# A change to a kernel

A Trainium2 kernel in Tile for eight cores. Each change is traced through the code before it is run; then its result is given, and at the end why.

## The inputs

From the reference program:

~~~python
D_MODEL = 1024
BATCH = 1
SEQ = 512
DEPTH = 2
DN_HEADS = 8
DN_HEAD_DIM = 128
DN_WIDTH = DN_HEADS * DN_HEAD_DIM
DN_CONV = 4
DN_CHUNK = 64
DA_HEADS = 12
DA_HEAD_DIM = 64
DA_WIDTH = DA_HEADS * DA_HEAD_DIM
DA_PATTERNS = ((128, 1), (512, 4), (2048, 16))
DA_BLOCK = 128
ALIBI_MAX_EXP = 8.0
D_FF = 2816
MACARON_WEIGHT = 0.5
NORM_EPS = 1e-6
N_ADA = 9
IN_SPLITS = (3 * DN_WIDTH, DN_WIDTH, DN_HEADS, DN_HEADS,
             DA_WIDTH, DA_WIDTH, DA_WIDTH, D_MODEL, D_MODEL)
IN_COLS = 3 * DN_WIDTH + DN_WIDTH + 2 * DN_HEADS + 3 * DA_WIDTH + 2 * D_MODEL
kernel_name = "hybrid_deltanet_dilated_attn_macaron_adaln"
_drawn_inputs = setup_float32
def setup_float32(seed: int = 0) -> dict:
    key = jax.random.key(0)
    ks = jax.random.split(key, 24)
    f32 = jnp.float32
    D = D_MODEL
    def nrm(k, shape, scale):
        return jax.random.normal(k, shape, f32) * scale
    x = nrm(ks[0], (BATCH, SEQ, D), 1.0)
    c = nrm(ks[1], (BATCH, D), 1.0)
    ada_w = nrm(ks[2], (DEPTH, D, N_ADA * D), 0.5 * D ** -0.5)
    ada_b = nrm(ks[3], (DEPTH, N_ADA * D), 0.02)
    ln_ffn1 = 1.0 + nrm(ks[4], (DEPTH, D), 0.02)
    ln_mix = 1.0 + nrm(ks[5], (DEPTH, D), 0.02)
    ln_ffn2 = 1.0 + nrm(ks[6], (DEPTH, D), 0.02)
    ffn1_wg = nrm(ks[7], (DEPTH, D, D_FF), D ** -0.5)
    ffn1_wu = nrm(ks[8], (DEPTH, D, D_FF), D ** -0.5)
    ffn1_wd = nrm(ks[9], (DEPTH, D_FF, D), D_FF ** -0.5)
    w_in = nrm(ks[10], (DEPTH, D, IN_COLS), D ** -0.5)
    conv_w = nrm(ks[11], (DEPTH, DN_CONV, 3 * DN_WIDTH), DN_CONV ** -0.5)
    a_log = jnp.log(jax.random.uniform(ks[12], (DEPTH, DN_HEADS), f32, 1.0, 16.0))
    dt = jnp.exp(jax.random.uniform(ks[13], (DEPTH, DN_HEADS), f32,
                                    math.log(1e-3), math.log(1e-1)))
    dt_bias = dt + jnp.log(-jnp.expm1(-dt))
    dn_norm = 1.0 + nrm(ks[14], (DEPTH, DN_HEAD_DIM), 0.02)
    w_a = nrm(ks[15], (DEPTH, DN_WIDTH, D), DN_WIDTH ** -0.5)
    w_b = nrm(ks[16], (DEPTH, DA_WIDTH, D), DA_WIDTH ** -0.5)
    w_o = nrm(ks[17], (DEPTH, D, D), D ** -0.5)
    ffn2_wg = nrm(ks[18], (DEPTH, D, D_FF), D ** -0.5)
    ffn2_wu = nrm(ks[19], (DEPTH, D, D_FF), D ** -0.5)
    ffn2_wd = nrm(ks[20], (DEPTH, D_FF, D), D_FF ** -0.5)
    final_norm = 1.0 + nrm(ks[21], (D,), 0.02)
    return {"x": x, "c": c, "ada_w": ada_w, "ada_b": ada_b,
            "ln_ffn1": ln_ffn1, "ln_mix": ln_mix, "ln_ffn2": ln_ffn2,
            "ffn1_wg": ffn1_wg, "ffn1_wu": ffn1_wu, "ffn1_wd": ffn1_wd,
            "w_in": w_in, "conv_w": conv_w, "a_log": a_log, "dt_bias": dt_bias,
            "dn_norm": dn_norm, "w_a": w_a, "w_b": w_b, "w_o": w_o,
            "ffn2_wg": ffn2_wg, "ffn2_wu": ffn2_wu, "ffn2_wd": ffn2_wd,
            "final_norm": final_norm}
def setup_float32(seed=0):
    import zlib
    import numpy as np
    out = dict(_drawn_inputs(seed))
    spreads = {}
    factors = {'ln_ffn1': 8.0, 'ln_mix': 8.0, 'ln_ffn2': 8.0, 'dn_norm': 8.0, 'final_norm': 2.75}
    for name, (base, spread) in spreads.items():
        noise = np.random.default_rng([zlib.crc32(name.encode()), seed]).standard_normal(out[name].shape)
        drawn = base * np.exp(spread * noise) if base else spread * noise
        out[name] = __import__('jax').numpy.asarray(drawn.astype(out[name].dtype))
    for name, factor in factors.items():
        out[name] = (out[name] * factor).astype(out[name].dtype)
    return out
def setup_inputs():
    return {k: jnp.asarray(v).astype(jnp.bfloat16) for k, v in setup_float32(0).items()}
~~~

## The kernel

This version passes the check below. Parts that the changes do not touch are left out, as marked.

~~~python
import ml_dtypes
import random
import numpy as np
from concourse import mybir, bass
BF = mybir.dt.bfloat16
F32 = mybir.dt.float32
HF = mybir.dt.float16
I32 = mybir.dt.int32
AF = mybir.ActivationFunctionType
ALU = mybir.AluOpType
AX = mybir.AxisListType
GROUPS = [list(range(8))]
CORES = ("core_a", "core_b", "hbm")
DEPTH = 2
SEARCH = 400
T = 256
NH = 2
TO = 32
EPS = 1e-6
RSQRT_MAGIC = 0x5F3759DF
L1_A, L1_B, L1_C = 0.11463525851192408, -3.5626643057106246, 8.61387020717565
RS_K, RS_B, RS_C = 4.997312533629441, -3.3343944204772953, 0.3755279533567447
LEVELS = (2, 4, 8, 16, 32, 64)
FT = ((0, 128), (128, 128), (256, 96))
def input_shard_spec():
    return {
        "ada_w": (None, None, CORES),
        "ffn1_wg": (None, None, CORES),
        "ffn1_wu": (None, None, CORES),
        "ffn1_wd": (None, CORES, None),
        "ffn2_wg": (None, None, CORES),
        "ffn2_wu": (None, None, CORES),
        "ffn2_wd": (None, CORES, None),
        "a_log": (None, CORES),
        "dt_bias": (None, CORES),
    }
def _const_f16():
    i = np.arange(128)[:, None]
    j = np.arange(128)[None, :]
    def lower(s):
        return (i // (2 * s) == j // (2 * s)) & ((i // s) % 2 == 1) & ((j // s) % 2 == 0)
    parts = [p.astype(np.float32) for p in ((i == j), (i <= j), (i > j))]
    parts.append(-lower(1).astype(np.float32))
    parts.append(-lower(1).T.astype(np.float32))
    for s in LEVELS:
        parts.append(-lower(s).T.astype(np.float32))
    return np.concatenate(parts, axis=1).astype(np.float16)
def _attn_bias():
    slopes = 2.0 ** (-8.0 * np.arange(1, 13) / 12.0)
    q = np.arange(128)[:, None]
    c = np.arange(512)[None, :]
    d = 384 + q - c
    mult = ((d >= 0) & (d <= 128)).astype(int) + ((d >= 0) & (d % 4 == 0)) + ((d >= 0) & (d % 16 == 0))
    lm = np.where(mult > 0, np.log(np.maximum(mult, 1)), -30000.0)
    out = np.zeros((8, 128, 2, 512), np.float32)
    for core in range(8):
        for s, h in enumerate((core, 8 + core // 2)):
            out[core, :, s, :] = (np.where(mult > 0, -slopes[h] * d, 0.0) + lm) * 8.0
    return out
class K:
    pass
TABLES = {AF.Tanh: (0, 1), AF.Silu: (1,), AF.Exp: (0,)}
TICK, TICK_PHASE = 3.4133, 8.7
LAT = {"PE": 0.2, "DVE": 0.13, "ACT": 0.16, "Pool": 0.15, "W": 2.0, "X": 0.37, "OUT": 0.0}
class Op:
    __slots__ = ("eng", "fn", "cost", "table", "preds", "succs", "prio", "start", "end", "est", "left", "xfer", "idx", "lead", "deg", "cols", "key")
def _span(ap):
    pat = ap.ap
    ps, pn = pat[0]
    off = ap.offset
    p0, c0 = (off // ps, off % ps) if ps else (0, off)
    c1 = c0 + sum((n - 1) * st for st, n in pat[1:]) + 1
    return (p0, p0 + pn, c0, c1)
class Program:
    def __init__(self):
        self.ops = []
        self.writes, self.reads, self.touch = {}, {}, {}
        self.pred = {}
        self.psum = set()
        self.avail = {}
        self.wops = []
        self.lead = 0.0
    def record(self, eng, fn, cost, outs, ins, table=None, xfer=0.0):
        o = Op()
        o.eng, o.fn, o.cost, o.table, o.xfer = eng, fn, cost, table, xfer
        o.preds, o.succs, o.prio, o.idx = {}, [], 0.0, len(self.ops)
        o.est, o.lead, o.cols = 0.0, self.lead, 0
        o.key = outs[0].tensor.name if outs else ""
        self.ops.append(o)
        def dep(j, raw):
            if j != o.idx:
                p = self.ops[j]
                lat = 0.0 if (p.eng == eng and (eng == "PE" or not raw)) else LAT[p.eng]
                if not raw:
                    lat = min(lat, 0.15)
                o.preds[j] = max(o.preds.get(j, 0.0), lat)
        def hit(x, y):
            return x[0] < y[1] and y[0] < x[1] and x[2] < y[3] and y[2] < x[3]
        for a in list(outs) + list(ins):
            n = a.tensor.name
            if n not in self.touch:
                self.touch[n] = []
                pr = self.pred.get(n)
                if pr is not None and eng != "W":
                    for j in self.touch.get(pr, ()):
                        dep(j, False)
        for a in ins:
            n, sp = a.tensor.name, _span(a)
            o.est = max(o.est, self.avail.get(n, 0.0))
            for j, q in self.writes.get(n, ()):
                if n in self.psum or hit(sp, q):
                    dep(j, True)
            if n in self.psum:
                for j, q in self.reads.get(n, ()):
                    if self.ops[j].eng != eng:
                        dep(j, True)
        for a in outs:
            n, sp = a.tensor.name, _span(a)
            for j, q in self.reads.get(n, ()):
                if n in self.psum or hit(sp, q):
                    dep(j, False)
            for j, q in self.writes.get(n, ()):
                if hit(sp, q) or (eng == "PE" and n in self.psum):
                    dep(j, False)
            if eng == "X":
                self.writes[n] = [w for w in self.writes.get(n, ()) if not hit(sp, w[1])]
                self.reads[n] = [w for w in self.reads.get(n, ()) if not hit(sp, w[1])]
        for a in ins:
            self.reads.setdefault(a.tensor.name, []).append((o.idx, _span(a)))
            self.touch[a.tensor.name].append(o.idx)
        for a in outs:
            self.writes.setdefault(a.tensor.name, []).append((o.idx, _span(a)))
            self.touch[a.tensor.name].append(o.idx)
        if eng == "W":
            self.wops.append((o, outs[0].tensor.name))
        return o
    def schedule(self):
        ops = self.ops
        for o, n in self.wops:
            pr = self.pred.get(n)
            if pr is not None:
                for j in self.touch.get(pr, ()):
                    if ops[j].eng != "W":
                        o.preds[j] = max(o.preds.get(j, 0.0), 0.2)
        for a, b in zip(self.wops, self.wops[1:]):
            b[0].preds.setdefault(a[0].idx, 0.0)
# ... lines 147 to 160 left out
        for j in reversed(order):
            o = ops[j]
            own = o.cost + (0.4 + o.xfer if o.eng == "X" else 0.0)
            o.prio = own + max([ops[k].prio + lat for k, lat in o.succs], default=0.0)
        best = None
# ... lines 166 to 175 left out
        m, pri, st = best
# ... lines 177 to 191 left out
    def backward(self, key):
        ops = self.ops
        left = [len(o.succs) for o in ops]
        est, tail, clk, ready = [0.0] * len(ops), [0.0] * len(ops), {}, {}
# ... lines 196 to 198 left out
        for _ in range(len(ops)):
# ... lines 200 to 208 left out
            o, t = ops[i], max(s0, est[i])
            x = o.eng == "X"
            clk[eng] = t + (o.xfer if x else o.cost)
            tail[i] = t + o.cost + (0.3 + o.xfer if x else 0.0)
            for j, lat in o.preds.items():
                est[j] = max(est[j], tail[i] + lat)
                left[j] -= 1
                if left[j] == 0:
                    ready.setdefault(ops[j].eng, []).append(j)
        return tail
    def simulate(self, pri):
# ... lines 220 to 223 left out
        end = [0.0] * len(ops)
        clk = {}
        xclk = 0.0
        table = None
        cols = {}
        ready = {}
        for o in ops:
            if o.deg == 0:
                ready.setdefault(o.eng, []).append(o.idx)
        for _ in range(len(ops)):
            s0, e = 1e9, None
            for g, lst in ready.items():
                if lst:
                    t = max(clk.get(g, 0.0), min([est[i] for i in lst]))
                    if t < s0:
                        s0, e = t, g
# ... lines 240 to 243 left out
            elif e == "ACT":
                i = max(cand, key=lambda i: pri[i] - (4.0 if ops[i].table and table not in ops[i].table else 0.0))
            elif e == "W":
                i = min(cand)
# ... lines 248 to 250 left out
            o = ops[i]
            st = max(s0, est[i])
            cost = o.cost
            if o.table and table not in o.table:
                table = o.table[0]
                cost += 1.28
            if e == "PE":
                k = int((st + TICK_PHASE) / TICK)
                if cols.get(k - 1, 0) < 3060:
                    rate = 0.000833
                elif cols.get(k - 2, 0) < 3060:
                    rate = 0.000417
                else:
                    rate = 0.000513
                cost = max(0.025, o.cols * rate)
                cols[k] = cols.get(k, 0) + o.cols
            start[i] = st
            if e == "X":
                clk[e] = st + cost
                xclk = max(st + cost + 0.3, xclk) + o.xfer
                end[i] = xclk
            else:
                clk[e] = end[i] = st + cost
            for k, lat in o.succs:
                est[k] = max(est[k], end[i] + lat)
                left[k] -= 1
                if left[k] == 0:
                    ready.setdefault(ops[k].eng, []).append(k)
        return max(end), start, end
    def issue(self, on_table):
        table = None
        for o in self.schedule():
            if o.table and table not in o.table:
                table = o.table[0]
                on_table(table)
            if o.fn is not None:
                o.fn()
class Eng:
    def __init__(self, raw, name, prog):
        self._raw, self._name, self._prog = raw, name, prog
    def __getattr__(self, op):
        fn = getattr(self._raw, op)
        name, prog = self._name, self._prog
        def call(*args, **kw):
# ... lines 295 to 298 left out
            elif aps:
                outs.append(aps.pop(0))
            if kw.get("accum_out") is not None:
                outs.append(kw["accum_out"])
            ins = aps + [v for k, v in kw.items() if k not in ("out", "accum_out") and hasattr(v, "free_size")]
            n = outs[0].free_size()
            table = None
            if name == "PE":
                cost = max(0.025, n * 0.00042)
            elif name == "DVE":
                slow = any(a.dtype not in (HF, BF) or a.tensor.name in prog.psum for a in ins[:2] + outs[:1])
                per = 1.05 if slow else (0.26 if op in ("tensor_scalar", "tensor_copy") else 0.52)
                cost = 0.065 + n * per / 1000.0
            elif name == "ACT":
                cost = 0.05 + n * 0.84 / 1000.0 + (0.18 if len(outs) > 1 else 0.0)
                f = [a for a in args if not hasattr(a, "free_size") and a in TABLES]
                table = TABLES[f[0]] if f else None
            else:
                cost = 0.1 + n * 2.0 / 1000.0
            o = prog.record(name, lambda: fn(*args, **kw), cost, outs, ins, table)
            if name == "PE":
                o.cols = n
        return call
class Pool:
    def __init__(self, raw, bufs, prog, psum=False):
        self.raw, self.bufs, self.prog, self.psum, self.hist = raw, bufs, prog, psum, {}
    def tile(self, shape, dt, name, tag=None):
        t = self.raw.tile(shape, dt, name=name, tag=tag or name)
        nm = t[:].tensor.name
        if self.psum:
            self.prog.psum.add(nm)
        lst = self.hist.setdefault(tag or name, [])
        if len(lst) >= self.bufs:
            self.prog.pred[nm] = lst[-self.bufs]
        lst.append(nm)
        return t
def kernel(tc, ins, outs):
# ... lines 336 to 353 left out
    ):
        cp, wp, sp, s1 = Pool(cp_raw, 1, prog), Pool(wp_raw, 1, prog), Pool(sp_raw, 2, prog), Pool(s1_raw, 1, prog)
        pm0, pm1 = Pool(pm0_raw, 2, prog, True), Pool(pm1_raw, 2, prog, True)
        po0, po1, pa0, pa1 = [Pool(p, 1, prog, True) for p in (po0_raw, po1_raw, pa0_raw, pa1_raw)]
        V, S, PE, G = Eng(nc.vector, "DVE", prog), Eng(nc.scalar, "ACT", prog), Eng(nc.tensor, "PE", prog), Eng(nc.gpsimd, "Pool", prog)
        SY, SR = nc.sync, nc.scalar
        pools = {"m0": pm0, "m1": pm1, "o0": po0, "o1": po1, "a0": pa0, "a1": pa1}
        def bank(key, dt=F32):
            return pools[key].tile([128, 512 if dt == F32 else 1024], dt, name=key + {F32: "f", BF: "b", HF: "h"}[dt], tag=key)
        idt = cp.tile([128, 128], HF, name="idt")
        cst = cp.tile([128, 10 * 128], HF, name="cst")
        csm = cp.tile([8, 128], BF, name="csm")
        sm = cp.tile([48, 128], BF, name="smalls")
        sm2 = cp.tile([34, 128], BF, name="smalls2")
        ada_rows = [cp.tile([72, 128], BF, name=f"adab{l}") for l in range(DEPTH)]
        ahd = cp.tile([1, 4], BF, name="ahd")
        xin = wp.tile([TO, NH, 1024], BF, name="xin", tag="wd2")
        abias = cp.tile([128, 2, 512], F32, name="abias")
        chain = []
        def wload(out, in_, eff=1.0):
            d = SY.dma_start(out=out, in_=in_)
            depth = 6 if len(chain) < 18 else 3
            if len(chain) >= depth:
                tc.add_manual_dep(d.ins, chain[-depth].ins.name, mybir.DependencyInfo(mybir.DependencyClass.Sync, mybir.DependencyReason.DATA), reason="throttle")
            chain.append(d)
            prog.record("W", None, out.nbytes() / 360e3 / eff * 1.1, [out], [])
# ... lines 380 to 382 left out
        def load_ada(l):
            t = wp.tile([128, 8, 1152], BF, name="ada", tag="ada")
            for k in range(8):
                wload(t[:, k, :], ins["ada_w"][l][k * 128 : (k + 1) * 128, :])
            ada_t[l] = t
# ... lines 388 to 392 left out
        fin_row, dn_row, cv_row = 48, 56, 58
        def load_ln():
            for i, nm in enumerate(("ln_ffn1", "ln_mix", "ln_ffn2")):
                SY.dma_start(out=sm[16 * i : 16 * i + 16, :], in_=ins[nm][:, :].rearrange("l (a p) -> (l a) p", p=128))
        def load_small():
            SY.dma_start(out=sm2[0:8, :], in_=ins["final_norm"][:].rearrange("(a p) -> a p", p=128))
            SY.dma_start(out=sm2[8:10, :], in_=ins["dn_norm"][:, :])
            SY.dma_start(out=sm2[10:34, :], in_=ins["conv_w"][:, :, :].rearrange("l j (f c) -> (l j f) c", f=3)[:, bass.ds(pid * 128, 128)])
            SY.dma_start(out=ada_rows[1][:], in_=ins["ada_b"][1].rearrange("(g p) -> g p", p=128))
            SY.dma_start(out=ahd[0:1, 0:2], in_=ins["a_log"][:, :].rearrange("l o -> o l"))
            SY.dma_start(out=ahd[0:1, 2:4], in_=ins["dt_bias"][:, :].rearrange("l o -> o l"))
            SY.dma_start(out=cst[:], in_=cst_dram[:, 128:1408])
        W = {}
        def load_ffn(l, n):
            wg = wp.tile([128, 8, 352], BF, name=f"wg{l}{n}", tag=f"wg{n}")
            wu = wp.tile([128, 8, 352], BF, name=f"wu{l}{n}", tag=f"wu{n}")
            wd = wp.tile([128, 3, 1024], BF, name=f"wd{l}{n}", tag=f"wd{n}")
# ... lines 410 to 418 left out
        def load_mix(l, mid=None):
            win = wp.tile([128, 8, 1024], BF, name=f"win{l}", tag="win")
            wv = wp.tile([128, 8, 130], BF, name=f"wv{l}", tag="wv")
            src = ins["w_in"][l]
            def cols(dst, off, n):
                s = src[:, bass.ds(off, n)].rearrange("(k p) c -> p k c", p=128)
                if n > 64:
                    wload(dst[:, 0:4, :], s[:, 0:4, :], 0.5)
                    wload(dst[:, 4:8, :], s[:, 4:8, :], 0.5)
                else:
                    wload(dst, s, 0.5)
# ... lines 430 to 433 left out
            cols(wv[:, :, 129:130], pid + 4104, 1)
            if mid is not None:
                mid()
            cols(win[:, :, 384:512], pid * 128 + 3072, 128)
# ... lines 438 to 445 left out
        def load_out(l):
            wa = wp.tile([128, 8, 1024], BF, name=f"wa{l}", tag="wa")
            wb = wp.tile([128, 8, 1024], BF, name=f"wb{l}", tag="wb")
            wo = wp.tile([128, 8, 1024], BF, name=f"wo{l}", tag="ada")
# ... lines 450 to 472 left out
        identb = cp.tile([128, 128], BF, name="identb")
        V.tensor_copy(identb[:], ident)
        ones16 = cp.tile([128, 128], HF, name="ones16")
        V.memset(ones16[:], 1.0)
        ones = cp.tile([128, 128], BF, name="ones")
        V.memset(ones[:], 1.0)
        epst = cp.tile([128, 2, TO], BF, name="epst")
# ... lines 480 to 483 left out
        one1 = cp.tile([128, 2], F32, name="one1")
        V.memset(one1[:, 0:1], 1.0)
        V.memset(one1[:, 1:2], EPS)
        def lvl_mask(k):
            return cst[:, 256 + 128 * k : 384 + 128 * k]
        hT = [cp.tile([128, 8, TO], F32, name=f"h{h}") for h in range(NH)]
        smt = cp.tile([128, 272], F32, name="smt")
        ahc = cp.tile([128, 4], F32, name="ahc")
        cact = cp.tile([128, 8], HF, name="cact")
        col = lambda j: smt[:, j : j + 1]
        convd = [cp.tile([128, 12, 128], BF, name=f"convd{l}") for l in range(DEPTH)]
        dnh = [cp.tile([128, 1], F32, name=f"dnh{l}") for l in range(DEPTH)]
        def startup():
            pc = bank("m0", BF)
            PE.transpose(pc[:, 0:8], csm[:], identb[0:8, 0:8])
            S.activation(cact[:], pc[:, 0:8], AF.Silu)
            for h in range(NH):
                px = bank("m1", BF)
                for m in range(8):
                    PE.transpose(px[:, m * TO : (m + 1) * TO], xin[:, h, m * 128 : (m + 1) * 128], identb[0:TO, 0:TO])
                V.tensor_copy(hT[h][:].rearrange("p a b -> p (a b)"), px[:, 0 : 8 * TO])
            ptr = bank("m0", BF)
            PE.transpose(ptr[:, 128:200], ada_rows[0][:], identb[0:72, 0:72])
            PE.transpose(ptr[:, 0:48], sm[:], identb[0:48, 0:48])
            V.tensor_copy(smt[:, 128:200], ptr[:, 128:200])
            V.tensor_scalar(smt[:, 0:48], ptr[:, 0:48], 32.0 * RS_C, None, op0=ALU.mult)
        def late_consts():
            yield 3.0
            ptr = bank("a0", BF)
            PE.transpose(ptr[:, 0:34], sm2[:], identb[0:34, 0:34])
            PE.transpose(ptr[:, 72:144], ada_rows[1][:], identb[0:72, 0:72])
            V.tensor_scalar(smt[:, 48:56], ptr[:, 0:8], 32.0 * RS_C, None, op0=ALU.mult)
            V.tensor_copy(smt[:, 56:82], ptr[:, 8:34])
            V.tensor_copy(smt[:, 200:272], ptr[:, 72:144])
            pah = bank("a0")
            PE.matmul(pah[:, 0:4], ones[0:1, :], ahd[:], start=True, stop=True)
            V.tensor_copy(ahc[:], pah[:, 0:4])
            S.activation(ahc[:, 0:2], ahc[:, 0:2], AF.Exp)
            V.tensor_scalar(ahc[:, 0:2], ahc[:, 0:2], -1.0, None, op0=ALU.mult)
            for l in range(DEPTH):
                for j in range(4):
                    for f in range(3):
                        G.tensor_scalar(convd[l][:, f * 4 + j, :], identb[:], col(cv_row + (l * 4 + j) * 3 + f), None, op0=ALU.mult)
                    yield 0.5
                V.tensor_scalar(dnh[l][:], col(dn_row + l), 0.5 * RS_C, None, op0=ALU.mult)
        def exchange(stream, dst, src, **kw):
            def run():
                with tc.collective(replica_groups=GROUPS, shared_outs=[dst], sems=1, stream=stream) as cc:
                    inc = cc.remote_dma_broadcast_einops(dst, src, remote_sem=cc.sems[0], **kw)
                    cc.wait_inc(cc.sems[0], inc, acquire=[dst])
            prog.record("X", run, 0.25, [dst], [src], None, dst.nbytes() / 360e3)
        mods = {}
        def modulation(l):
            ada = ada_t[l]
            yield [ada]
            pm = bank("o1")
            for m in range(9):
                for k in range(8):
                    PE.matmul(pm[:, m : m + 1], ada[:, k, m * 128 : (m + 1) * 128], cact[:, k : k + 1], start=(k == 0), stop=(k == 7))
            snd = cp.tile([128, 9], F32, name=f"modsnd{l}")
            V.tensor_copy(snd[:], pm[:, 0:9])
            rcv = cp.tile([128, 8, 9], F32, name=f"modrcv{l}")
            exchange("mod", rcv[:], snd[:], repeat="R p f -> S p R f")
            yield [rcv]
            allm = cp.tile([128, 72], F32, name=f"modall{l}")
            V.tensor_tensor(allm[:], rcv[:].rearrange("p a b -> p (a b)"), smt[:, 128 + 72 * l : 200 + 72 * l], op=ALU.add)
            mod = K()
            mod.a, mod.sh, mod.g = [], [], []
            ag = cp.tile([128, 48], F32, name=f"modag{l}")
            shh = cp.tile([128, 24], HF, name=f"modsh{l}")
            for i, (nm, gs) in enumerate((("ln_ffn1", 16.0), ("ln_mix", 0.5), ("ln_ffn2", 16.0))):
                b = 24 * i
                r = lnrow[nm, l]
                V.scalar_tensor_tensor(ag[:, 8 * i : 8 * i + 8], allm[:, b + 8 : b + 16], 1.0, smt[:, r : r + 8], op0=ALU.add, op1=ALU.mult)
                V.tensor_scalar(ag[:, 24 + 8 * i : 32 + 8 * i], allm[:, b + 16 : b + 24], gs, None, op0=ALU.mult)
                V.tensor_copy(shh[:, 8 * i : 8 * i + 8], allm[:, b : b + 8])
                mod.a.append(ag[:, 8 * i : 8 * i + 8])
                mod.g.append(ag[:, 24 + 8 * i : 32 + 8 * i])
                mod.sh.append(shh[:, 8 * i : 8 * i + 8])
            mods[l] = mod
        def bc8(x):
            return x.unsqueeze(2).to_broadcast([128, 8, TO])
        def rsqrt(x, n, tag):
            y = s1.tile([128, n], F32, name="rs_y", tag="rsy" + tag)
            a = s1.tile([128, n], F32, name="rs_a", tag="rsa" + tag)
            V.tensor_scalar(y[:].bitcast(I32), x.bitcast(I32), -0.5, float(RSQRT_MAGIC), op0=ALU.mult, op1=ALU.add)
            V.tensor_tensor(a[:], y[:], y[:], op=ALU.mult)
            V.tensor_tensor(a[:], a[:], x, op=ALU.mult)
            V.scalar_tensor_tensor(a[:], a[:], RS_B, a[:], op0=ALU.add, op1=ALU.mult)
            V.scalar_tensor_tensor(y[:], a[:], RS_K, y[:], op0=ALU.add, op1=ALU.mult)
            return y
        ybuf = [cp.tile([128, 8, 8, TO], HF, name=f"ybuf{h}") for h in range(NH)]
        oabuf = [cp.tile([128, 8, TO], HF, name=f"oabuf{h}") for h in range(NH)]
        obbuf = [cp.tile([128, 8, TO], HF, name=f"obbuf{h}") for h in range(NH)]
        gbuf = [cp.tile([128, 8, 2, TO], HF, name=f"gbuf{h}") for h in range(NH)]
        def yk(h, k):
            return ybuf[h][:, k, :, :].rearrange("p r t -> p (r t)")
        def normed(h, a, sh, y):
            sq = s1.tile([128, 8, TO], BF, name="sq", tag=f"sq{h}")
            for q in range(2):
                S.activation(sq[:, 4 * q : 4 * q + 4, :], hT[h][:, 4 * q : 4 * q + 4, :], AF.Square)
            ha = s1.tile([128, 8, TO], F32, name="ha", tag=f"rtmp{h}")
# ... lines 586 to 588 left out
            for q in range(2):
                PE.matmul(ps[:, 0:TO], ones[:], epst[:, q, :], start=(q == 0), stop=False)
            for m in range(8):
                PE.matmul(ps[:, 0:TO], ones[:], sq[:, m, :], start=False, stop=(m == 7))
            yield [ps]
            r = rsqrt(ps[:, 0:TO], TO, f"n{h}")
            rb = r[:].unsqueeze(1).to_broadcast([128, 8, TO])
            if sh is None:
                V.tensor_tensor(y, ha[:], rb, op=ALU.mult)
            else:
                yt = s1.tile([128, 8, TO], HF, name="yt", tag=f"sq{h}")
# ... lines 600 to 603 left out
        def norm(h, mod, kind):
            y = s1.tile([128, 8, TO], HF, name="ysnd", tag=f"ysnd{h}")
            yield from normed(h, mod.a[kind], mod.sh[kind], y[:])
            for q in range(2):
                ks = slice(4 * q, 4 * q + 4)
                exchange(f"{'st'[q]}{h}", ybuf[h][:, ks, :, :], y[:, ks, :], repeat="R p m t -> S p m R t")
            yield [ybuf[h]]
        def residual(h, psrc, g):
            tmp = s1.tile([128, 8, TO], F32, name="rtmp", tag=f"rtmp{h}")
            V.tensor_tensor(tmp[:], psrc.rearrange("p (m t) -> p m t", m=8), bc8(g), op=ALU.mult)
            V.tensor_tensor(hT[h][:], hT[h][:], tmp[:], op=ALU.add)
        def ffn(h, l, n, mod, kind):
            wg, wu, wd = W["ffn", l, n]
            yield from norm(h, mod, kind)
            act = s1.tile([128, 3, T], HF, name="act", tag=f"qkv{h}")
            yield [wg]
            for j, (c0, mt) in enumerate(FT):
                pg, pu = [bank(f"{b}{h}") for b in (("m", "m"), ("a", "o"), ("m", "m"))[j]]
                for k in range(8):
                    PE.matmul(pg[:mt, 0:T], wg[:, k, c0 : c0 + mt], yk(h, k), start=(k == 0), stop=(k == 7))
                t = s1.tile([128, T], F32, name="sil_t", tag=(f"tv{h}", f"zg{h}")[j % 2])
                S.activation(t[:mt], pg[:mt, 0:T], AF.Silu)
                yield [wu]
                for k in range(8):
                    PE.matmul(pu[:mt, 0:T], wu[:, k, c0 : c0 + mt], yk(h, k), start=(k == 0), stop=(k == 7))
                V.scalar_tensor_tensor(act[:mt, j, :], t[:mt], 1.0 / 32.0, pu[:mt, 0:T], op0=ALU.mult, op1=ALU.mult)
                yield None
            part = s1.tile([128, 2, 8, 4, TO], HF, name="part", tag=f"P4{h}")
            pb = ybuf[h][:].rearrange("p a b c -> p (a b c)").rearrange("p (q R x) -> p q R x", q=2, R=8)
            for m in range(0, 8, 2):
                pd = bank(f"m{h}")
                for mm in range(2):
                    for j, (c0, kt) in enumerate(FT):
                        PE.matmul(pd[:, mm * T : (mm + 1) * T], wd[:kt, j, (m + mm) * 128 : (m + mm + 1) * 128], act[:kt, j, :], start=(j == 0), stop=(j == 2))
                for mm in range(2):
                    dst = part[:, m // 4, :, (m + mm) % 4, :]
                    srcv = pd[:, mm * T : (mm + 1) * T].rearrange("p (s t) -> p s t", s=8)
                    gc = mod.g[kind][:, m + mm : m + mm + 1]
                    if m in (2, 6):
                        S.activation(dst, srcv, AF.Copy, scale=gc)
                    else:
                        V.tensor_scalar(dst, srcv, gc, None, op0=ALU.mult)
                yield None
                if m % 4 == 2:
                    q = m // 4
                    exchange(f"{'st'[q]}{h}", pb[:, q, :, :].rearrange("p R (m t) -> p R m t", m=4), part[:, q, :, :, :], rearrange="R p S m t -> S p R m t")
            for q in range(2):
                pr = bank(f"m{h}")
                for r in range(8):
                    PE.matmul(pr[:, 0:128], ident, pb[:, q, r, :], start=(r == 0), stop=(r == 7))
                hs = hT[h][:, 4 * q : 4 * q + 4, :]
                V.tensor_tensor(hs, hs, pr[:, 0:128].rearrange("p (m t) -> p m t", m=4), op=ALU.add)
        qz = [cp.tile([128, 2, T], HF, name=f"qz{h}") for h in range(NH)]
        for h in range(NH):
            G.memset(qz[h][64:128, 0, :], 0.0)
            G.memset(qz[h][0:64, 1, :], 0.0)
        mixc = {}
        for l in range(DEPTH):
            c = K()
            c.dg, c.dnh = convd[l], dnh[l]
            c.S = cp.tile([128, 128], F32, name=f"state{l}")
            c.Sb = None
            c.kT, c.vt, c.xin = [None, None], [None, None], [None, None]
            c.scan_done = [False, False]
            c.ybg, c.gates = [None, None], [None, None]
            mixc[l] = c
        def proj(pdst, win, h, m):
            for k in range(8):
                PE.matmul(pdst, win[:, k, m * 128 : (m + 1) * 128], yk(h, k), start=(k == 0), stop=(k == 7))
        def out_mm(pdst, w, rcv):
            for m in range(8):
                for r in range(8):
                    PE.matmul(pdst[:, m * TO : (m + 1) * TO], w[:, r, m * 128 : (m + 1) * 128], rcv[:, r, :], start=(r == 0), stop=(r == 7))
                if m % 2 == 1:
                    yield None
        def attention(h, l):
            win, wv, wa, wb, wo = W["mix", l]
            c = mixc[l]
            A = f"a{h}"
# ... lines 683 to 687 left out
            kT = cp.tile([128, T], HF, name="kT", tag=f"kT{h}")
# ... lines 689 to 692 left out
            for t in range(2):
                for k in range(8):
                    PE.matmul(pv[:, t * 128 : (t + 1) * 128], ybuf[h][:, k, 4 * t : 4 * t + 4, :].rearrange("p r t -> p (r t)"), wv[:, k, 0:128], start=(k == 0), stop=(k == 7))
            vt = cp.tile([128, 2, 128], HF, name="vt", tag=f"vt{h}")
            S.copy(vt[:].rearrange("p a b -> p (a b)"), pv[:, 0:256])
# ... lines 698 to 704 left out
            gsnd = s1.tile([128, 8, 2, TO], HF, name="gsnd", tag=f"pT{h}")
            S.activation(gsnd[:].rearrange("p s a t -> p a s t"), pga[:].rearrange("p (a s t) -> p a s t", a=2, s=8), AF.Tanh, scale=0.5)
            yield [gsnd]
            exchange(f"g{h}", gbuf[h][:], gsnd[:], rearrange="R p S a t -> S p R a t")
            if h == 1:
                while c.vt[0] is None:
                    yield 1.0
            ob = s1.tile([128, T], HF, name="ob", tag=f"ob{h}")
            for s in range(2):
                rows = slice(64 * s, 64 * s + 64)
                pT = s1.tile([128, 4, T], HF, name="pT", tag=f"pT{h}")
                for t in range(2):
# ... lines 717 to 723 left out
                    sc = s1.tile([128, 512], F32, name="sc", tag=f"sc{h}")
                    mx = s1.tile([128, 2], F32, name="mx", tag=f"mx{h}")
                    V.tensor_tensor_reduce(out=sc[:, :n], in0=pS_[:, :n], in1=abias[:, s, 384 - 128 * qi : 512], scale=0.125, scalar=-1e30, op0=ALU.add, op1=ALU.max, accum_out=mx[:, 0:1])
                    V.tensor_scalar(mx[:, 1:2], mx[:, 0:1], -1.0, None, op0=ALU.mult)
                    yield [mx]
                    p = s1.tile([128, 512], HF, name="p", tag=f"p{h}")
                    ls = s1.tile([128, 1], F32, name="ls", tag=f"ls{h}")
# ... lines 731 to 751 left out
            pyb = bank(A)
            yield from out_mm(pyb, wb, obbuf[h])
            ybg = s1.tile([128, 8, TO], F32, name="ybg", tag=f"ybg{h}")
            V.scalar_tensor_tensor(ybg[:], gbuf[h][:, :, 1, :], 1.0, pyb[:, 0:T].rearrange("p (m t) -> p m t", m=8), op0=ALU.add, op1=ALU.mult)
            c.ybg[h] = ybg
        b2 = lambda m: m.unsqueeze(1).to_broadcast([128, 2, 128])
        def mixer(h, l, mod):
            win, wv, wa, wb, wo = W["mix", l]
            c = mixc[l]
            MB, OB = f"m{h}", f"o{h}"
            yield from norm(h, mod, 1)
            run(attention(h, l))
            yield [win]
            xq = cp.tile([128, 3, 3 + T], HF, name="xq", tag=f"xq{h}")
            if h == 0:
                V.memset(xq[:, :, 0:3], 0.0)
            else:
                while c.xin[0] is None:
                    yield 0.5
                V.tensor_copy(xq[:, :, 0:3], c.xin[0][:, :, T : T + 3])
# ... lines 772 to 779 left out
            for t in range(2):
                for k in range(8):
                    PE.matmul(pba[:, t * 2 : t * 2 + 2], ybuf[h][:, k, 4 * t : 4 * t + 4, :].rearrange("p r t -> p (r t)"), wv[:, k, 128:130], start=(k == 0), stop=(k == 7))
            ba = s1.tile([128, 2, 2], F32, name="ba", tag=f"ba{h}")
            V.tensor_copy(ba[:], pba[:, 0:4].rearrange("p (t c) -> p t c", t=2))
# ... lines 785 to 788 left out
            qkv = s1.tile([128, 3, T], HF, name="qkv", tag=f"qkv{h}")
            pc = bank(MB)
            for f in range(2):
                for j in range(4):
                    PE.matmul(pc[:, f * T : (f + 1) * T], c.dg[:, f * 4 + j, :], xq[:, f, j : j + T], start=(j == 0), stop=(j == 3))
            tt_ = s1.tile([128, 2, T], F32, name="ctanh", tag=f"c2{h}")
            S.activation(tt_[:].rearrange("p a b -> p (a b)"), pc[:], AF.Tanh, scale=0.5)
            V.scalar_tensor_tensor(qkv[:, 0:2, :].rearrange("p a b -> p (a b)"), tt_[:].rearrange("p a b -> p (a b)"), 1.0, pc[:], op0=ALU.add, op1=ALU.mult)
            pc2 = bank(OB)
            for j in range(4):
                PE.matmul(pc2[:, 0:T], c.dg[:, 8 + j, :], xq[:, 2, j : j + T], start=(j == 0), stop=(j == 3))
            tv = s1.tile([128, T], F32, name="tv", tag=f"tv{h}")
            S.activation(tv[:], pc2[:, 0:T], AF.Tanh, scale=0.5)
            V.scalar_tensor_tensor(qkv[:, 2, :], tv[:], 1.0, pc2[:, 0:T], op0=ALU.add, op1=ALU.mult)
            beta = s1.tile([128, 2], F32, name="beta", tag=f"beta{h}")
            S.activation(beta[:], ba[:, :, 0], AF.Tanh, scale=0.5)
            sq = s1.tile([128, 2, T], BF, name="sqqk", tag=f"E{h}")
            S.activation(sq[:].rearrange("p a b -> p (a b)"), qkv[:, 0:2, :].rearrange("p a b -> p (a b)"), AF.Square)
            V.tensor_scalar(beta[:], beta[:], 0.5, 0.5, op0=ALU.mult, op1=ALU.add)
            hb = s1.tile([128, 2], F32, name="hb", tag=f"hb{h}")
            V.tensor_scalar(hb[:], beta[:], 0.5, None, op0=ALU.mult)
            ga = s1.tile([128, 2], F32, name="ga", tag=f"ga{h}")
            V.tensor_scalar(ga[:], ba[:, :, 1], ahc[:, 2 + l : 3 + l], None, op0=ALU.add)
            na = s1.tile([128, 2], F32, name="na", tag=f"na{h}")
# ... lines 813 to 818 left out
            s4 = s1.tile([128, 4], F32, name="s4", tag=f"s4{h}")
            V.tensor_scalar(s4[:], pss[:, 0:4], 0.25, EPS, op0=ALU.mult, op1=ALU.add)
            r4 = rsqrt(s4[:], 4, f"q{h}")
            rqk = s1.tile([128, 2, 2, 128], HF, name="rqk", tag=f"rqk{h}")
# ... lines 823 to 828 left out
            l0 = s1.tile([128, 2], F32, name="l0", tag=f"l0{h}")
            le = s1.tile([128, 2], F32, name="le", tag=f"le{h}")
# ... lines 831 to 837 left out
            gh = s1.tile([128, 2, 2], HF, name="gh", tag=f"gh{h}")
            gl = s1.tile([128, 2], F32, name="gl", tag=f"gl{h}")
# ... lines 840 to 843 left out
            gU = s1.tile([128, 2, 2, 128], HF, name="gU", tag=f"gU{h}")
# ... lines 845 to 860 left out
            E = s1.tile([128, 2, 2, 128], HF, name="E", tag=f"E{h}")
            S.activation(E[:].rearrange("p a b c -> p (a b c)"), pD[:], AF.Exp)
            eg = s1.tile([128, 262], F32, name="eg", tag=f"eg{h}")
            S.activation(eg[:], pe2[:, 0:262], AF.Exp)
            qkn = s1.tile([128, 2, T], HF, name="qkn", tag=f"qkn{h}")
# ... lines 866 to 871 left out
            Em = s1.tile([128, 2, 2, 128], HF, name="Em", tag=f"Em{h}")
# ... lines 873 to 882 left out
            M = s1.tile([128, 2, 128], HF, name="M", tag=f"M{h}")
# ... lines 884 to 891 left out
            TT = sp.tile([128, 2, 2, 128], HF, name="TT", tag=f"TT{h}")
            V.tensor_tensor(TT[:, :, 0, :], M[:], b2(lvl_mask(0)), op=ALU.mult)
            N = s1.tile([128, 2, 128], HF, name="N", tag=f"N{h}")
            S.copy(N[:].rearrange("p t c -> p (t c)"), pN[:, 0:256])
            bg = s1.tile([128, 2], F32, name="bg", tag=f"bg{h}")
            V.tensor_tensor(bg[:], beta[:], eg[:, 256:258], op=ALU.mult)
            AT = s1.tile([128, 2, 128], HF, name="AT", tag=f"AT{h}")
# ... lines 899 to 902 left out
            Ns = s1.tile([128, 6, 2, 128], HF, name="Ns", tag=f"P4{h}")
# ... lines 904 to 906 left out
            kbg = s1.tile([128, 2, 128], HF, name="kbg", tag=f"kbg{h}")
            kd = s1.tile([128, 2, 128], HF, name="kd", tag=f"kd{h}")
            vb = s1.tile([128, 2, 128], HF, name="vb", tag=f"vb{h}")
# ... lines 910 to 914 left out
            for i in range(6):
                pX = [bank(MB) for _ in range(2)]
                X = sp.tile([128, 2, 128], HF, name="X", tag=f"X{h}")
# ... lines 918 to 921 left out
                if i == 0:
                    qg = s1.tile([128, T], HF, name="qg", tag=f"qg{h}")
                    V.tensor_tensor(qg[:], qkn[:, 0, :], eg[:, 0:T], op=ALU.mult)
                pY = [bank(MB) for _ in range(2)]
                Tn = sp.tile([128, 2, 2, 128], HF, name="TT", tag=f"TT{h}")
# ... lines 927 to 934 left out
                TT = Tn
                if i == 2:
                    pz = bank(OB)
                    proj(pz[:, 0:T], win, h, 3)
                    zg = s1.tile([128, T], F32, name="zg", tag=f"zg{h}")
                    tz = s1.tile([128, T], F32, name="tz", tag=f"tv{h}")
# ... lines 941 to 947 left out
            wT = s1.tile([128, 2, 128], HF, name="wT", tag=f"N{h}")
            S.mul(wT[:].rearrange("p a b -> p (a b)"), pW[:, 0:256], -1.0)
            if h == 1:
                while not c.scan_done[0]:
                    yield 0.5
            po = bank(OB)
            for t in range(2):
                yield [wT] + ([c.Sb] if c.Sb is not None else [])
                first = c.Sb is None
                pU = bank(MB)
                PE.matmul(pU[:, 0:128], TT[:, t, 1, :], vb[:, t, :], start=True, stop=first)
                if not first:
                    PE.matmul(pU[:, 0:128], wT[:, t, :], c.Sb[:], start=False, stop=True)
                yield [pU]
                vn = s1.tile([128, 128], HF, name="vn", tag=f"vn{h}")
                V.tensor_copy(vn[:], pU[:, 0:128])
                yield [vn]
                last = h == NH - 1 and t == 1
                if not last:
                    pS = bank(MB)
                    PE.matmul(pS[:, 0:128], kd[:, t, :], vn[:], start=True, stop=True)
                osl = po[:, t * 128 : (t + 1) * 128]
                if not first:
                    PE.matmul(osl, c.Sb[:], qg[:, t * 128 : (t + 1) * 128], start=True, stop=False)
                PE.matmul(osl, vn[:], AT[:, t, :], start=first, stop=True)
                if not last:
                    yield [pS]
                    Sb = sp.tile([128, 128], HF, name="Sb", tag="Sb")
                    if first:
                        V.tensor_copy(Sb[:], pS[:, 0:128])
                        V.tensor_copy(c.S[:], pS[:, 0:128])
                    else:
                        V.scalar_tensor_tensor(Sb[:], c.S[:], eg[:, 260 + t : 261 + t], pS[:, 0:128], op0=ALU.mult, op1=ALU.add)
                        if not (h == NH - 1):
                            V.scalar_tensor_tensor(c.S[:], c.S[:], eg[:, 260 + t : 261 + t], pS[:, 0:128], op0=ALU.mult, op1=ALU.add)
                    c.Sb = Sb
            c.scan_done[h] = True
            yield [po]
            so = s1.tile([128, T], BF, name="so", tag=f"rqk{h}")
            S.activation(so[:], po[:, 0:T], AF.Square)
            ogz = s1.tile([128, T], F32, name="ogz", tag=f"gU{h}")
            V.scalar_tensor_tensor(ogz[:], po[:, 0:T], c.dnh[:], zg[:], op0=ALU.mult, op1=ALU.mult)
            yield [so]
            pos = bank(MB)
# ... lines 992 to 994 left out
            s2 = s1.tile([128, 2], F32, name="s2", tag=f"s2{h}")
            V.tensor_scalar(s2[:], pos[:, 0:2], 1.0 / 128.0, EPS, op0=ALU.mult, op1=ALU.add)
            r2 = rsqrt(s2[:], 2, f"o{h}")
            dgo = s1.tile([128, 2, 128], HF, name="diag", tag=f"M{h}")
            for i in range(2):
                V.tensor_scalar(dgo[:, i, :], ident, r2[:, i : i + 1], None, op0=ALU.mult)
            yield [dgo]
            pob = bank(MB)
            PE.matmul(pob[:, 0:T], ones16[:], dgo[:].rearrange("p a b -> p (a b)"), start=True, stop=True)
            yield [pob]
            oa = s1.tile([128, 8, TO], HF, name="oa", tag=f"oa{h}")
            V.tensor_tensor(oa[:].rearrange("p a b -> p (a b)"), ogz[:], pob[:, 0:T], op=ALU.mult)
            exchange(f"s{h}", oabuf[h][:], oa[:], rearrange="R p S t -> S p R t")
            yield [oabuf[h], wa]
            pya = bank(MB)
            yield from out_mm(pya, wa, oabuf[h])
            yield [pya]
            mgt = s1.tile([128, 8, TO], F32, name="mgt", tag=f"rtmp{h}")
            V.scalar_tensor_tensor(mgt[:], gbuf[h][:, :, 0, :], 1.0, pya[:, 0:T].rearrange("p (m t) -> p m t", m=8), op0=ALU.add, op1=ALU.mult)
            while c.ybg[h] is None:
                yield 0.5
            yield [c.ybg[h]]
            mg = s1.tile([128, 8, TO], HF, name="mgb", tag=f"mgb{h}")
            V.tensor_tensor(mg[:], mgt[:], c.ybg[h][:], op=ALU.add)
            yield [mg, wo]
            pho = bank(MB)
            yield from out_mm(pho, wo, mg)
            yield [pho]
            residual(h, pho[:, 0:T], mod.g[1])
        def final(h):
            y = s1.tile([128, 8, TO], HF, name="yfin", tag=f"ysnd{h}")
            yield from normed(h, smt[:, fin_row : fin_row + 8], None, y[:])
# ... lines 1027 to 1029 left out
                PE.transpose(pf[0:TO, m * 128 : (m + 1) * 128], y[:, m, :], ident)
            yield [pf]
            fo = s1.tile([TO, 1024], BF, name="fo", tag=f"P4{h}")
            V.tensor_copy(fo[:, 0:512], pf[0:TO, 0:512])
            S.copy(fo[:, 512:1024], pf[0:TO, 512:1024])
            yield [fo]
            fr = wp.tile([TO, 8, 1024], BF, name=f"fr{h}", tag=("win", "wa")[h])
            exchange(f"s{h}", fr[:], fo[:], repeat="R p c -> S p R c")
            prog.record("OUT", lambda: SY.dma_start(out=outs[0][0, h * T : (h + 1) * T, :].rearrange("(r p) c -> p r c", p=TO), in_=fr[:]), 0.1, [], [fr[:]])
        def run(g, h=None):
            if h is not None:
                prog.lead = 1.0 - h
            for _ in g:
                pass
        for x, t in ((csm, 3.5), (idt, 4.0), (xin, 6.0), (sm, 11.0), (sm2, 19.0), (ada_rows[0], 8.0), (ada_rows[1], 19.0), (ahd, 19.0), (cst, 20.0)):
            prog.avail[x[:].tensor.name] = t
        startup()
        run(late_consts())
        run(modulation(0))
        for l in range(DEPTH):
            for h in range(NH):
                run(ffn(h, l, 1, mods[l], 0), h)
            if l == 0:
                run(modulation(1))
            for h in range(NH):
                run(mixer(h, l, mods[l]), h)
            for h in range(NH):
                run(ffn(h, l, 2, mods[l], 2), h)
        for h in range(NH):
            run(final(h), h)
        def on_table(t):
            SR.preload_act_table_set({0: "exp_and_others", 1: "silu_and_others"}[t])
        with tc.manual_schedule(engines={mybir.EngineType.PE, mybir.EngineType.Activation, mybir.EngineType.DVE}):
            prog.issue(on_table)
~~~

## The check

Each version is built for the chip and then run in the instruction-level simulator with its race detector on. The run must end, and the outputs must be finite and agree with the reference within bounds. A version can fail by a data race, a semaphore race, a deadlock, NaN or inf, wrong values, a read of memory that it has not written, or a refusal by the build. The simulator fills memory that was never written with NaN and refuses most reads of bytes that still belong to an earlier tile. Tile gives a tile its slot at its first write; tiles of one tag take their slots in the order in which the code first writes them, while other ready work may be reordered; a deadlock over slots is found when the kernel is built.

## Change 1, to the kernel above

~~~diff
--- before.py
+++ after.py
@@ -98,12 +98,13 @@
             return x[0] < y[1] and y[0] < x[1] and x[2] < y[3] and y[2] < x[3]
         for a in list(outs) + list(ins):
             n = a.tensor.name
-            if n not in self.touch:
+            first = n not in self.touch
+            if first:
                 self.touch[n] = []
-                pr = self.pred.get(n)
-                if pr is not None and eng != "W":
-                    for j in self.touch.get(pr, ()):
-                        dep(j, False)
+            pr = self.pred.get(n)
+            if pr is not None and eng != "W" and (first or n not in self.psum):
+                for j in self.touch.get(pr, ()):
+                    dep(j, False)
         for a in ins:
             n, sp = a.tensor.name, _span(a)
             o.est = max(o.est, self.avail.get(n, 0.0))
@@ -266,11 +267,13 @@
                 cols[k] = cols.get(k, 0) + o.cols
             start[i] = st
             if e == "X":
-                clk[e] = st + cost
+                clk[e] = clk["Pool"] = st + cost
                 xclk = max(st + cost + 0.3, xclk) + o.xfer
                 end[i] = xclk
             else:
                 clk[e] = end[i] = st + cost
+                if e == "Pool":
+                    clk["X"] = st + cost
             for k, lat in o.succs:
                 est[k] = max(est[k], end[i] + lat)
                 left[k] -= 1
@@ -491,7 +494,7 @@
         ahc = cp.tile([128, 4], F32, name="ahc")
         cact = cp.tile([128, 8], HF, name="cact")
         col = lambda j: smt[:, j : j + 1]
-        convd = [cp.tile([128, 12, 128], BF, name=f"convd{l}") for l in range(DEPTH)]
+        convd = {}
         dnh = [cp.tile([128, 1], F32, name=f"dnh{l}") for l in range(DEPTH)]
         def startup():
             pc = bank("m0", BF)
@@ -521,10 +524,6 @@
             S.activation(ahc[:, 0:2], ahc[:, 0:2], AF.Exp)
             V.tensor_scalar(ahc[:, 0:2], ahc[:, 0:2], -1.0, None, op0=ALU.mult)
             for l in range(DEPTH):
-                for j in range(4):
-                    for f in range(3):
-                        G.tensor_scalar(convd[l][:, f * 4 + j, :], identb[:], col(cv_row + (l * 4 + j) * 3 + f), None, op0=ALU.mult)
-                    yield 0.5
                 V.tensor_scalar(dnh[l][:], col(dn_row + l), 0.5 * RS_C, None, op0=ALU.mult)
         def exchange(stream, dst, src, **kw):
             def run():
@@ -629,7 +628,7 @@
                 V.scalar_tensor_tensor(act[:mt, j, :], t[:mt], 1.0 / 32.0, pu[:mt, 0:T], op0=ALU.mult, op1=ALU.mult)
                 yield None
             part = s1.tile([128, 2, 8, 4, TO], HF, name="part", tag=f"P4{h}")
-            pb = ybuf[h][:].rearrange("p a b c -> p (a b c)").rearrange("p (q R x) -> p q R x", q=2, R=8)
+            pb = s1.tile([128, 2, 8, 128], HF, name="pbuf", tag=f"c2{h}")
             for m in range(0, 8, 2):
                 pd = bank(f"m{h}")
                 for mm in range(2):
@@ -660,7 +659,7 @@
         mixc = {}
         for l in range(DEPTH):
             c = K()
-            c.dg, c.dnh = convd[l], dnh[l]
+            c.dnh = dnh[l]
             c.S = cp.tile([128, 128], F32, name=f"state{l}")
             c.Sb = None
             c.kT, c.vt, c.xin = [None, None], [None, None], [None, None]
@@ -758,6 +757,7 @@
         def mixer(h, l, mod):
             win, wv, wa, wb, wo = W["mix", l]
             c = mixc[l]
+            c.dg = convd[l]
             MB, OB = f"m{h}", f"o{h}"
             yield from norm(h, mod, 1)
             run(attention(h, l))
@@ -1002,7 +1002,7 @@
             pob = bank(MB)
             PE.matmul(pob[:, 0:T], ones16[:], dgo[:].rearrange("p a b -> p (a b)"), start=True, stop=True)
             yield [pob]
-            oa = s1.tile([128, 8, TO], HF, name="oa", tag=f"oa{h}")
+            oa = s1.tile([128, 8, TO], HF, name="oa", tag=f"qg{h}")
             V.tensor_tensor(oa[:].rearrange("p a b -> p (a b)"), ogz[:], pob[:, 0:T], op=ALU.mult)
             exchange(f"s{h}", oabuf[h][:], oa[:], rearrange="R p S t -> S p R t")
             yield [oabuf[h], wa]
@@ -1014,7 +1014,7 @@
             while c.ybg[h] is None:
                 yield 0.5
             yield [c.ybg[h]]
-            mg = s1.tile([128, 8, TO], HF, name="mgb", tag=f"mgb{h}")
+            mg = s1.tile([128, 8, TO], HF, name="mgb", tag=f"ysnd{h}")
             V.tensor_tensor(mg[:], mgt[:], c.ybg[h][:], op=ALU.add)
             yield [mg, wo]
             pho = bank(MB)
@@ -1036,6 +1036,11 @@
             fr = wp.tile([TO, 8, 1024], BF, name=f"fr{h}", tag=("win", "wa")[h])
             exchange(f"s{h}", fr[:], fo[:], repeat="R p c -> S p R c")
             prog.record("OUT", lambda: SY.dma_start(out=outs[0][0, h * T : (h + 1) * T, :].rearrange("(r p) c -> p r c", p=TO), in_=fr[:]), 0.1, [], [fr[:]])
+        def conv_diag(l):
+            convd[l] = cp.tile([128, 12, 128], BF, name=f"convd{l}", tag="convd")
+            for f in range(3):
+                for j in range(4):
+                    S.activation(convd[l][:, f * 4 + j, :], identb[:], AF.Copy, scale=col(cv_row + (l * 4 + j) * 3 + f))
         def run(g, h=None):
             if h is not None:
                 prog.lead = 1.0 - h
@@ -1051,6 +1056,7 @@
                 run(ffn(h, l, 1, mods[l], 0), h)
             if l == 0:
                 run(modulation(1))
+            conv_diag(l)
             for h in range(NH):
                 run(mixer(h, l, mods[l]), h)
             for h in range(NH):
~~~

### Trace

1. Hunks in order.
   - `record`: the edge to the previous tile of a tag was added at a tile's first recorded touch only. It is now added for every non-W op on a non-PSUM tile.
   - `simulate`: X and Pool clocks are tied together.
   - `convd` becomes a dict, and the 24 Pool `tensor_scalar` builds leave `late_consts`.
   - `pb` leaves `ybuf[h]` for an `s1` tile of tag `c2{h}`.
   - `c.dg` is set in `mixer`.
   - `oa` moves to tag `qg{h}` and `mg` to `ysnd{h}`.
   - `conv_diag(l)` builds 12 diagonals on ACT, tag `convd`, one slot, before each layer's mixers.

2. `record`. Can the extra edges close a cycle, or read a missing name?
   - `first` is local, and `touch[n]` is still made once. `dep(j, False)` looks up `LAT[p.eng]`; PE, DVE, ACT, Pool, W, X and OUT are all keys.
   - Every j in `touch[pr]` was recorded earlier, and `j != o.idx` guards the op itself, so these edges run forward in index.
   - The only backward-capable edges are in `schedule`, where a W op gets every non-W toucher of its predecessor. A toucher of the old weight already precedes that W op, which precedes the readers of the new weight. The new edge "old toucher to new reader" lies along that path and adds no cycle.
   - `touch[pr]` is complete only if the predecessor's users are recorded first. That is checked per tag below.

3. `simulate`. `clk[e] = clk["Pool"] = st + cost` and `clk["X"] = st + cost` write plain numbers, and `clk.get(g, 0.0)` reads them. They change modelled start times and hence issue order, but not the preds. Parts of `simulate` and `schedule` are left out. All cores run one program, so the order is the same on all of them.

4. `convd`. Who writes each diagonal under the name that the matmul reads?
   - The old index was `f * 4 + j` with column `cv_row + (l * 4 + j) * 3 + f`; the new code uses the same pair with the loops swapped.
   - First trip, l=0, f=0, j=0: slice 0, column 58. Middle, f=1, j=2: slice 6, column 58+6+1=65. Last, l=1, f=2, j=3: slice 11, column 58+21+2=81.
   - `V.tensor_copy(smt[:, 56:82], ptr[:, 8:34])` writes columns 56 to 81, and `run(late_consts())` is recorded earlier, so each read has a RAW edge.
   - Readers use `c.dg[:, f * 4 + j, :]` and `c.dg[:, 8 + j, :]`, slices 0 to 11, all written.
   - `c.dg = convd[l]` runs in the mixer body, after `conv_diag(l)`, so the dict key exists.

5. Is the ACT form legal? Input is bf16 SBUF, output bf16 SBUF, scale is an fp32 `[128,1]` SBUF operand. The Trainium skill's ScalarE page allows a per-partition pointer scale and lists copy among the functions in every table set, so `table = None` is sound for `AF.Copy`. An identity times an fp32 scalar, rounded to bf16, gives the same numbers as the Pool product. The scale is a keyword with `free_size`, so it enters `ins` and is tracked; the first lines of `call` are left out, but the printed `ins` expression covers this.

6. One slot for two layers. Could `convd1` overwrite `convd0` while PE reads it?
   - Creation order is `convd0`, mixers of layer 0, then `convd1`, so `pred["convd1"]` is `convd0` and its touch list already holds both halves' conv matmuls.
   - With the old rule only slice 0 would have had the edge; the other 11 writes, needing just `identb` and `smt`, could be issued ahead. The new condition `first or n not in self.psum` gives all 12 the edge, so all follow the layer 0 matmuls in issue order. Tile releases the slot after all accessors and supplies the semaphore waits.

7. `pb`, shape. `[128, 2, 8, 128]` HF is 2048 elements, 4096 bytes; the old view of `ybuf` was 8·8·32 = 2048 elements split the same way. The exchange writes `pb[:, q, :, :]` as R, m=4, t=32; the matmul reads `pb[:, q, r, :]`, 128 columns, moving, with `ident` stationary. q=0 and q=1 together write all 4096 bytes. No element is read unwritten.

8. `pb`, slot. The tag order for each h is pbuf (ffn1, l=0), ctanh (l=0), pbuf (ffn2), pbuf (ffn1, l=1), ctanh, pbuf.
   - ctanh l=0 has pbuf as pred, touched by two X writes and 16 PE reads, all recorded in the earlier `ffn`. The ACT write of ctanh waits for them.
   - pbuf (ffn2) has ctanh as pred, read last by the `scalar_tensor_tensor` into `qkv[:, 0:2]`. Both X ops, q=0 and q=1, now carry the edge, so neither is issued ahead of it.
   - pbuf to pbuf between ffn2 of layer 0 and ffn1 of layer 1: the residual adds into `hT` feed the next norm, which precedes the next part exchange.
   - Each tag's first writes therefore come in a consistent order, and no later tile is needed by an earlier one, so no slot cycle shows.

9. Peers write pbuf remotely. May a peer land data while this core still reads ctanh?
   - The exchange declares `shared_outs=[dst]` inside `tc.collective`, and a collective has ready signals for which its peers wait. A ready for `dst` depends on the earlier use of those bytes.
   - Could q=1's ready go out before the release that q=0 waits for? Both are issued after the ctanh ops by step 8. How the builder attaches the slot wait to a second partial destination is not printed; this stays the one residual doubt.
   - On receipt, `cc.wait_inc(..., acquire=[dst])` precedes the PE reads.

10. `ybuf` without the alias. The part exchange no longer waits for `yk` readers. It no longer overwrites them either. The next norm exchange writes `ybuf[h][:, ks, :, :]`, and `record` scans `reads` of `ybuf`, so the wg/wu and projection reads still order it. Streams `s{h}` and `t{h}` keep their sequence: part depends on norm through `act`, and the next norm on part through `hT`.

11. `oa` in `qg{h}`. The last qg reads are `PE.matmul(osl, c.Sb[:], qg[...])` into `po`. `oa` is made from `ogz`, which reads `po`, so it comes later by data. The next layer's `qg` has `oa` as pred, touched by its DVE write and by the exchange that reads it. At h=0, t=0 the qg read is skipped, but t=1 reads it. Both tiles are 256 halves, 512 bytes.

12. `mg` in `ysnd{h}`. The mixer's `ysnd` is last read by its two exchanges into `ybuf[h]`, whose projections lead to `mg`. The next `ysnd` (ffn2) depends on `residual`, which reads `pho`, computed from `mg`. `yfin` follows ffn2's `ysnd` likewise. No early overwrite and no cycle.

13. Space per partition. `c2` grows from 2048 to 4096 bytes for two h: +4096. `convd` drops one of two 3072-byte slots: −3072. The `oa` and `mgb` tags go: −4·512 = −2048. Net −1024 bytes, so capacity gets no worse.

14. Removed Pool work. The waits on the diagonals were derived from accesses, and the conv matmuls now derive them from ACT writes instead. No hand-written semaphore is left behind. A `yield` remains in `late_consts`, so it is still a generator for `run`.

15. Weighing. Every new tile has a writer before its readers, legal operands and a complete predecessor list, and space shrinks. The riskiest access is the remote write of pbuf's second half into the slot that held ctanh; it is held by the per-op predecessor edge in `record` together with `shared_outs=[dst]`. The forecast is a pass, with a small chance of a slot-related race or deadlock there.

Verdict before the run: it passes the check (chance of passing: 82 in 100).

### Result

The version passed the check.

## Why change 1 passed

A near version deadlocked:

~~~text
concourse.bass_interp.DeadlockException: Deadlock detected!
Tile wo0_210 (needed by I-227, InstDMACopy from kernel.py::376) is waiting for a slot of tag 'ada' of pool 'wts' (bufs=1); all of that tag's slots are held by ada_186.
Tile convd1_825 (needed by I-1504, InstActivation from kernel.py::320) is waiting for a slot of tag 'convd' of pool 'const' (bufs=1); all of that tag's slots are held by convd0_420.
If the tiles on a line above must be live at the same time, raise bufs= for their tag or give some of them another tag.
Core 0, ins I-230, InstDMACopy from kernel.py::376 deadlocked waiting for instruction I-227, InstDMACopy from kernel.py::376 to complete in instruction I-230
[cut]
~~~

From that version to this one:

~~~diff
--- before.py
+++ after.py
@@ -99,10 +99,11 @@
         for a in list(outs) + list(ins):
             n = a.tensor.name
-            if n not in self.touch:
+            first = n not in self.touch
+            if first:
                 self.touch[n] = []
-                pr = self.pred.get(n)
-                if pr is not None and eng != "W":
-                    for j in self.touch.get(pr, ()):
-                        dep(j, False)
+            pr = self.pred.get(n)
+            if pr is not None and eng != "W" and (first or n not in self.psum):
+                for j in self.touch.get(pr, ()):
+                    dep(j, False)
         for a in ins:
             n, sp = a.tensor.name, _span(a)
~~~

The easiest break is the single `convd` slot. `conv_diag(1)` makes 12 ACT writes that need only `identb` and `smt`, both ready early, while layer 0's conv matmuls still have to read `convd0`.

The near version differs in `record` alone. There `if n not in self.touch` gave the edge to the predecessor's touchers only to the first recorded write, slice 0. The other 11 could be placed ahead on ACT. `tc.manual_schedule` lists `Activation`, so the program's own order governs that engine. The message fits: `convd1_825`, needed by an `InstActivation`, waits for the slot "held by convd0_420". The readers that would release it likely need ACT work queued behind that write. The `wo0_210` line, waiting on `ada_186`, is likely a consequence; the message does not prove which line came first.

The passing version evaluates `if pr is not None and eng != "W" and (first or n not in self.psum)` on every touch, so all 12 writes follow every recorded toucher of `convd0`. The rule comes from the code and the message: with one slot and an engine whose order `tc.manual_schedule` fixes, every op that may come first on the new tile must be ordered after the old tile's users whenever those users need work queued behind it. The same line covers the second `pbuf` exchange; the near version held that exchange without the line, but the printed part of its message does not name `pbuf`, so no failure there is shown.

On a chip. No chip run of this version is shown, and a pass in the simulator leaves that open.

The trace in hindsight. The forecast was right, and by the right cause. Step 6 decided it: "With the old rule only slice 0 would have had the edge; the other 11 writes" could run ahead. The near run shows that as a build-time slot deadlock rather than the overwrite that the step's question asked about.

The recounted columns 58, 65 and 81, the 16 reads of `pbuf` and the net −1024 bytes hold.

Step 15 ranked `pbuf` as riskiest; the message names `convd`. Step 9's doubt about the second partial destination rested on unprinted builder behaviour; the pass settles it for the simulator only. Steps 3 and 5 touched left-out lines and said so.

To carry over. When a custom scheduler's tiles share a one-slot tag, check that every op that could be issued first on the new tile, and not just the first recorded one, is ordered after all users of the old tile.
